# Whole-tile weight grouping in the linear layers, and a regrouped final output store

A Trainium2 kernel in Tile, reviewed for correctness before it was run.

## The reference

~~~python
import math
import jax, jax.numpy as jnp
from jax import lax
import numpy as np
D_MODEL = 2048
BATCH = 1
SEQ = 256
DEPTH = 2
GRID_W = 64
CTX_LEN = 256
N_MLA_HEADS = 8
Q_RANK = 512
KV_RANK = 256
QK_NOPE = 128
QK_ROPE = 64
V_HEAD = 128
QK_HEAD = QK_NOPE + QK_ROPE
ATTN_SCALE = QK_HEAD ** -0.5
MLA_IN = Q_RANK + KV_RANK + QK_ROPE
MLA_OUT = N_MLA_HEADS * V_HEAD
Q_BLOCK = 128
ROPE_AXIS = QK_ROPE // 2
ROPE_FREQS = ROPE_AXIS // 2
ROPE_THETA = 10000.0
POOL_WIDTH = D_MODEL // 2
POOL_WINDOWS = (2, 4, 8, 16)
POOL_GROUPS = len(POOL_WINDOWS)
POOL_GROUP = POOL_WIDTH // POOL_GROUPS
IN_WIDTH = MLA_IN + POOL_WIDTH
EVEN_MIX_WIDTH = MLA_OUT + POOL_WIDTH
FOURIER_GROUPS = 4
FOURIER_GROUP = D_MODEL // FOURIER_GROUPS
D_FF = 4 * D_MODEL
EPS = 1e-6
N_EVEN = (DEPTH + 1) // 2
N_ODD = DEPTH // 2
kernel_name = 'hybrid_mla_pool_fourier_dit'
def rmsnorm(x, g):
    xf = x.astype(jnp.float32)
    y = xf * lax.rsqrt(jnp.mean(xf * xf, axis=-1, keepdims=True) + EPS)
    return (y * g.astype(jnp.float32)).astype(x.dtype)
def modulate(h, shift, scale):
    return h * (1 + scale) + shift
def axial_rope_tables(n):
    rows = n // GRID_W
    r = jnp.broadcast_to(jnp.arange(rows, dtype=jnp.float32)[:, None], (rows, GRID_W)).reshape(n)
    col = jnp.broadcast_to(jnp.arange(GRID_W, dtype=jnp.float32)[None, :], (rows, GRID_W)).reshape(n)
    inv = ROPE_THETA ** (-2.0 * jnp.arange(ROPE_FREQS, dtype=jnp.float32) / ROPE_AXIS)
    ang = jnp.stack([r[:, None] * inv, col[:, None] * inv], axis=1)
    ang = jnp.broadcast_to(ang[:, :, None, :], (n, 2, 2, ROPE_FREQS)).reshape(n, QK_ROPE)
    return jnp.cos(ang), jnp.sin(ang)
def rotate_half_axial(x):
    xr = x.reshape(x.shape[:-1] + (2, 2, ROPE_FREQS))
    return jnp.concatenate([-xr[..., 1:, :], xr[..., :1, :]], axis=-2).reshape(x.shape)
def apply_rope(x, cos, sin):
    return x * cos + rotate_half_axial(x) * sin
def mla_queries(p, q_norm, w_uq):
    b, n, _ = p.shape
    q = (rmsnorm(p[..., :Q_RANK], q_norm) @ w_uq).reshape(b, n, N_MLA_HEADS, QK_HEAD)
    return q[..., :QK_NOPE], q[..., QK_NOPE:]
def mla_keys(p, kv_norm, w_ukv):
    b, n, _ = p.shape
    kv_lat = p[..., Q_RANK:Q_RANK + KV_RANK]
    k_rope = p[..., Q_RANK + KV_RANK:MLA_IN]
    kv = (rmsnorm(kv_lat, kv_norm) @ w_ukv).reshape(b, n, N_MLA_HEADS, QK_NOPE + V_HEAD)
    return kv[..., :QK_NOPE], k_rope, kv[..., QK_NOPE:]
def attend(qn, qr, kn, kr, v):
    s = jnp.einsum('bqhd,bkhd->bhqk', qn, kn) + jnp.einsum('bqhr,bkr->bhqk', qr, kr)
    p = jax.nn.softmax(s.astype(jnp.float32) * ATTN_SCALE, axis=-1).astype(v.dtype)
    return jnp.einsum('bhqk,bkhd->bqhd', p, v)
def latent_attention(qn, qr, kn, kr, v):
    b, n, h, _ = qn.shape
    nb = n // Q_BLOCK
    def to_blocks(t):
        return jnp.moveaxis(t.reshape((b, nb, Q_BLOCK) + t.shape[2:]), 1, 0)
    out = lax.map(lambda qs: attend(qs[0], qs[1], kn, kr, v), (to_blocks(qn), to_blocks(qr)))
    return jnp.moveaxis(out, 0, 1).reshape(b, n, h * V_HEAD)
def multiscale_pool(u, w_pool, pool_scale):
    b, n, _ = u.shape
    ug = u.reshape(b, n, POOL_GROUPS, POOL_GROUP).astype(jnp.float32)
    cs = jnp.concatenate([jnp.zeros((b, 1, POOL_GROUPS, POOL_GROUP), jnp.float32),
                          jnp.cumsum(ug, axis=1)], axis=1)
    t = jnp.arange(n)
    means = []
    for gi, w in enumerate(POOL_WINDOWS):
        lo = jnp.clip(t - w // 2, 0, n)
        hi = jnp.clip(t + w // 2, 0, n)
        cg = cs[:, :, gi]
        means.append((cg[:, hi] - cg[:, lo]) / (hi - lo).astype(jnp.float32)[None, :, None])
    pooled = (jnp.stack(means, axis=2) - ug).astype(u.dtype)
    y = jnp.einsum('bngc,gcd->bngd', pooled, w_pool)
    return y.reshape(b, n, POOL_WIDTH) * pool_scale
def even_mixer(hx, hc, w_in, q_norm, w_uq, kv_norm, w_ukv, w_pool, pool_scale, w_out, cos, sin, ctx_out):
    px = hx @ w_in
    pc = hc @ w_in
    qn, qr = mla_queries(px, q_norm, w_uq)
    kn, kr, v = mla_keys(px, kv_norm, w_ukv)
    ckn, ckr, cv = mla_keys(pc, kv_norm, w_ukv)
    qr = apply_rope(qr, cos[:, None, :], sin[:, None, :])
    kr = apply_rope(kr, cos, sin)
    kn_all = jnp.concatenate([ckn, kn], axis=1)
    kr_all = jnp.concatenate([ckr, kr], axis=1)
    v_all = jnp.concatenate([cv, v], axis=1)
    attn_x = latent_attention(qn, qr, kn_all, kr_all, v_all)
    pool_x = multiscale_pool(px[..., MLA_IN:], w_pool, pool_scale)
    yx = jnp.concatenate([attn_x, pool_x], axis=-1) @ w_out
    if not ctx_out:
        return yx, None
    b, l, _ = hc.shape
    cqn, cqr = mla_queries(pc, q_norm, w_uq)
    attn_c = attend(cqn, cqr, ckn, ckr, cv).reshape(b, l, MLA_OUT)
    pool_c = multiscale_pool(pc[..., MLA_IN:], w_pool, pool_scale)
    yc = jnp.concatenate([attn_c, pool_c], axis=-1) @ w_out
    return yx, yc
def fourier_mixer(h, w_out):
    b, n, _ = h.shape
    hg = h.astype(jnp.float32).reshape(b, n, FOURIER_GROUPS, FOURIER_GROUP)
    f = jnp.fft.fftn(hg, axes=(1, 3), norm='ortho').real
    return f.reshape(b, n, D_MODEL).astype(h.dtype) @ w_out
def sq_relu_mlp(h, w1, w2):
    return jnp.square(jax.nn.relu(h @ w1)) @ w2
def setup_inputs(seed: int = 0) -> dict:
    key = jax.random.key(seed)
    ks = jax.random.split(key, 20)
    def nrm(k, shape, scale):
        return jax.random.normal(k, shape, jnp.float32) * scale
    return {
        'x': nrm(ks[0], (BATCH, SEQ, D_MODEL), 1.0),
        'c': nrm(ks[1], (BATCH, D_MODEL), 1.0),
        'ctx': nrm(ks[2], (BATCH, CTX_LEN, D_MODEL), 1.0),
        'c_ctx': nrm(ks[3], (D_MODEL,), 1.0),
        'w_mod': nrm(ks[4], (DEPTH, D_MODEL, 6 * D_MODEL), 0.5 * D_MODEL ** -0.5),
        'b_mod': nrm(ks[5], (DEPTH, 6 * D_MODEL), 0.02),
        'norm1': 1.0 + nrm(ks[6], (DEPTH, D_MODEL), 0.05),
        'norm2': 1.0 + nrm(ks[7], (DEPTH, D_MODEL), 0.05),
        'w_in': nrm(ks[8], (N_EVEN, D_MODEL, IN_WIDTH), D_MODEL ** -0.5),
        'q_norm': 1.0 + nrm(ks[9], (N_EVEN, Q_RANK), 0.05),
        'w_uq': nrm(ks[10], (N_EVEN, Q_RANK, N_MLA_HEADS * QK_HEAD), Q_RANK ** -0.5),
        'kv_norm': 1.0 + nrm(ks[11], (N_EVEN, KV_RANK), 0.05),
        'w_ukv': nrm(ks[12], (N_EVEN, KV_RANK, N_MLA_HEADS * (QK_NOPE + V_HEAD)), KV_RANK ** -0.5),
        'w_pool': nrm(ks[13], (N_EVEN, POOL_GROUPS, POOL_GROUP, POOL_GROUP), POOL_GROUP ** -0.5),
        'pool_scale': 1.0 + nrm(ks[14], (N_EVEN, POOL_WIDTH), 0.1),
        'w_out_even': nrm(ks[15], (N_EVEN, EVEN_MIX_WIDTH, D_MODEL), EVEN_MIX_WIDTH ** -0.5),
        'w_out_odd': nrm(ks[16], (N_ODD, D_MODEL, D_MODEL), D_MODEL ** -0.5),
        'w_mlp1': nrm(ks[17], (DEPTH, D_MODEL, D_FF), D_MODEL ** -0.5),
        'w_mlp2': nrm(ks[18], (DEPTH, D_FF, D_MODEL), D_FF ** -0.5),
        'final_norm': 1.0 + nrm(ks[19], (D_MODEL,), 0.05),
    }
def reference(x, c, ctx, c_ctx, w_mod, b_mod, norm1, norm2, w_in, q_norm, w_uq, kv_norm, w_ukv,
              w_pool, pool_scale, w_out_even, w_out_odd, w_mlp1, w_mlp2, final_norm):
    n = x.shape[1]
    cos, sin = axial_rope_tables(n)
    cos = cos.astype(x.dtype)
    sin = sin.astype(x.dtype)
    for l in range(DEPTH):
        last = l == DEPTH - 1
        even = l % 2 == 0
        i = l // 2
        mod_x = (jax.nn.silu(c) @ w_mod[l] + b_mod[l])[:, None, :]
        sh1, sc1, g1, sh2, sc2, g2 = jnp.split(mod_x, 6, axis=-1)
        hx = modulate(rmsnorm(x, norm1[l]), sh1, sc1)
        need_ctx = (not last) or even
        if need_ctx:
            mod_c = jax.nn.silu(c_ctx) @ w_mod[l] + b_mod[l]
            csh1, csc1, cg1, csh2, csc2, cg2 = jnp.split(mod_c, 6, axis=-1)
            hc = modulate(rmsnorm(ctx, norm1[l]), csh1, csc1)
        if even:
            yx, yc = even_mixer(hx, hc, w_in[i], q_norm[i], w_uq[i], kv_norm[i], w_ukv[i],
                                w_pool[i], pool_scale[i], w_out_even[i], cos, sin, not last)
        else:
            yx = fourier_mixer(hx, w_out_odd[i])
            yc = None if last else fourier_mixer(hc, w_out_odd[i])
        x = x + g1 * yx
        x = x + g2 * sq_relu_mlp(modulate(rmsnorm(x, norm2[l]), sh2, sc2), w_mlp1[l], w_mlp2[l])
        if not last:
            ctx = ctx + cg1 * yc
            ctx = ctx + cg2 * sq_relu_mlp(modulate(rmsnorm(ctx, norm2[l]), csh2, csc2),
                                          w_mlp1[l], w_mlp2[l])
    return rmsnorm(x, final_norm)
_drawn_inputs = setup_inputs
def setup_inputs(seed=0):
    import zlib
    import numpy as np
    out = dict(_drawn_inputs(seed))
    spreads = {}
    factors = {'ctx': 5.174,
     'norm1': 3.855,
     'q_norm': 8.0,
     'w_uq': 2.997,
     'kv_norm': 8.0,
     'pool_scale': 2.755,
     'norm2': 4.68}
    for name, (base, spread) in spreads.items():
        noise = np.random.default_rng([zlib.crc32(name.encode()), seed]).standard_normal(out[name].shape)
        drawn = base * np.exp(spread * noise) if base else spread * noise
        out[name] = __import__('jax').numpy.asarray(drawn.astype(out[name].dtype))
    for name, factor in factors.items():
        out[name] = (out[name] * factor).astype(out[name].dtype)
    return out
~~~

## The kernel before

This version passed the check below.

~~~python
import math
from contextlib import ExitStack
import numpy as np
import concourse.bass as bass
import concourse.tile as tile
from concourse import mybir
from concourse._compat import with_exitstack
F32 = mybir.dt.float32
F32R = mybir.dt.float32r
AF = mybir.ActivationFunctionType
ALU = mybir.AluOpType
AX = mybir.AxisListType
P = 128
T = 256
D = 2048
NB = D // P
DFF = 8192
NH = 8
NP = NH // 2
QR = 512
KVR = 256
EPS = 1e-6
FIRST = T / math.sqrt(T * 512)
SCALE = 192 ** -0.5
WINDOWS = (2, 4, 8, 16)
LATE = 2
V_N1 = (0, 16)
V_N2 = (32, 48)
V_FN = 64
V_QN = 80
V_KN = 84
V_PS = 86
V_BM = (94, 190)
V_END = 286
@with_exitstack
def hybrid_dit(ctx: ExitStack, tc: tile.TileContext, xT, ctxT, c2, cb_in, vecs, wmod_s, wmod0, wmod1,
               w_kq, w_pl, w_uq, w_ukv, w_pool, w_oe, w_oo, w1, w2,
               rope, band, ident_in, sel_in, dftc, dftn, out):
    nc = tc.nc
    ctx.enter_context(tc.manual_schedule(engines={mybir.EngineType.SP, mybir.EngineType.PE}))
    cp = ctx.enter_context(tc.tile_pool(name="cp", bufs=1))
    wp = ctx.enter_context(tc.tile_pool(name="wp", bufs=6))
    hp = ctx.enter_context(tc.tile_pool(name="hp", bufs=6))
    ap = ctx.enter_context(tc.tile_pool(name="ap", bufs=36))
    sp = ctx.enter_context(tc.tile_pool(name="sp", bufs=8))
    sq = ctx.enter_context(tc.tile_pool(name="sq", bufs=2))
    tp = ctx.enter_context(tc.tile_pool(name="tp", bufs=4))
    pp = ctx.enter_context(tc.tile_pool(name="pp", bufs=8, space=bass.MemoryType.PSUM))
    def unit(name="u"):
        return ap.tile([P, 512], F32R, name=name, tag="a")
    def funit(name="fu"):
        return ap.tile([P, 512], F32, name=name, tag="a")
    def scr(name="s"):
        return sp.tile([P, T], F32, name=name, tag="s")
    def stat(name):
        return sq.tile([P, T], F32, name=name, tag="st")
    def bank(name="mm"):
        return pp.tile([P, 512], F32, name=name, tag="mm")
    def tiny(n, name="t"):
        return tp.tile([P, 16], F32, name=name, tag=name)[:, :n]
    def half(b, i):
        return b[:, i * T:(i + 1) * T]
    def mm(o, l, r, start, stop):
        nc.tensor.matmul(o, l, r, start=start, stop=stop, skip_group_check=True)
    todo, late = [], []
    pace = [0.0, 0.0]
    whole = set()
    def mod_vector(l, which, norm=None):
        src = wmod0[which - 2] if l == 0 else wmod1[which]
        for j in range(NB):
            todo.append((l, which, norm, j, src[j]))
    def mod_step():
        l, which, norm, j, src = todo.pop(0)
        w = wp.tile([P, 2048], F32, name="W", tag="W")
        nc.sync.dma_start(w, src)
        late.append((w, l, which, norm, j))
    def mod_sums():
        while late:
            w, l, which, norm, j = late.pop(0)
            nc.vector.scalar_tensor_tensor(w, w, 1.0, cb, ALU.mult, ALU.mult,
                                           accum_out=mods[l][:, which, j:j + 1])
            if j == NB - 1:
                whole.add((l, which))
                v = mods[l][:, which]
                b = V_BM[l] + which * NB
                nc.vector.tensor_tensor(v, v, vec[:, b:b + NB], ALU.add)
                if norm is not None:
                    scales(mods[l], which, norm)
    def mod_rest():
        while todo:
            mod_step()
            mod_sums()
        mod_sums()
        pace[1] = 0.0
    def load(src, n=2048):
        mod_sums()
        w = wp.tile([P, 2048], F32, name="W", tag="W")
        nc.sync.dma_start(w[:, :n], src)
        pace[1] += pace[0]
        while pace[1] >= 1 and todo:
            pace[1] -= 1
            mod_step()
        return w
    def split(w, lo, n, nn):
        h = hp.tile([P, 1024], F32R, name="H", tag="H")
        l = hp.tile([P, 1024], F32R, name="L", tag="L")
        nc.scalar.copy(h[:, :n], w[:, lo:lo + n])
        nc.vector.tensor_tensor(l[:, :n], w[:, lo:lo + n], h.bitcast(F32)[:, :n], ALU.subtract)
        return [(h[:, i:i + nn], l[:, i:i + nn]) for i in range(0, n, nn)]
    def split_act(u, src, n=T):
        nc.scalar.copy(u[:, :n], src)
        nc.vector.tensor_tensor(u[:, n:2 * n], src, u.bitcast(F32)[:, :n], ALU.subtract)
    def split_pair(h, l, src):
        nc.scalar.copy(h, src)
        nc.vector.tensor_tensor(l, src, h.bitcast(F32), ALU.subtract)
    def wide(ps, wts, j, acts, first, last):
        js = slice(j * P, (j + 1) * P)
        n = len(wts)
        for k, (h, l) in enumerate(wts):
            mm(ps, h[:, js], acts[k], first and k == 0, False)
            mm(ps[:, T:], l[:, js], acts[k][:, :T], False, last and k == n - 1)
    def wides(outs, wts, acts, first, last, done):
        n = len(wts)
        for j, ps in enumerate(outs):
            for k, (h, _) in enumerate(wts):
                mm(ps, h[:, j * P:(j + 1) * P], acts[k], first and k == 0, False)
        for j, ps in enumerate(outs):
            for k, (_, l) in enumerate(wts):
                mm(ps[:, T:], l[:, j * P:(j + 1) * P], acts[k][:, :T], False, last and k == n - 1)
            if last:
                done(j)
    def narrow(o, wts, j, acts, first, last):
        js = slice(j * P, (j + 1) * P)
        n = len(wts)
        for k, (h, l) in enumerate(wts):
            mm(o, h[:, js], acts[k][:, :T], first and k == 0, False)
            mm(o, h[:, js], acts[k][:, T:], False, False)
            mm(o, l[:, js], acts[k][:, :T], False, last and k == n - 1)
    def plain(o, wts, j, acts, first, last):
        js = slice(j * P, (j + 1) * P)
        n = len(wts)
        for k, w in enumerate(wts):
            mm(o, w[:, js], acts[k], first and k == 0, last and k == n - 1)
    def linear(tiles, acts, evac, nb=4, slim=False, drain=False):
        own = slim and drain
        if own:
            ps = [half(bank(), 0) for _ in range(nb)]
        elif slim:
            banks = [bank() for _ in range(nb // 2)]
            ps = [half(banks[j // 2], j % 2) for j in range(nb)]
        else:
            ps = [bank() for _ in range(nb)]
        for i, (srcs, k0) in enumerate(tiles):
            for s, src in enumerate(srcs):
                w = load(src)
                final = i == len(tiles) - 1
                for k in (0, 2):
                    wts = split(w, k * 512, 1024, 512)
                    first, last = i == 0 and k == 0, final and k == 2
                    part = acts[k0 + k:k0 + k + 2]
                    whole_tile = not slim and i > 0 and not (drain and final)
                    if whole_tile and k == 0:
                        held = wts
                        yield
                        continue
                    if whole_tile:
                        wts, part = held + wts, acts[k0:k0 + 4]
                    if drain and final:
                        if k == 0:
                            held = wts
                            yield
                            continue
                        wts, part = held + wts, acts[k0:k0 + 4]
                    elif not slim:
                        wides(ps[4 * s:4 * s + 4], wts, part, first, last,
                              lambda j: evac(4 * s + j, ps[4 * s + j]))
                        yield
                        continue
                    for j in range(4):
                        o = ps[4 * s + j]
                        if slim:
                            narrow(o, wts, j, part, first and (own or j % 2 == 0), last and (own or j % 2 == 1))
                        else:
                            wide(o, wts, j, part, first, last)
                        if last and (own or not slim):
                            evac(4 * s + j, o)
                        elif last and j % 2:
                            evac(4 * s + j - 1, ps[4 * s + j - 1])
                            evac(4 * s + j, o)
                    yield
    def run(steps):
        for _ in steps:
            pass
    def weave(main, filler):
        for n in main:
            for _ in range(n):
                next(filler, None)
        run(filler)
    def sumsq(acc, src, first):
        if first:
            nc.scalar.square(acc, src)
        else:
            q = scr("q")
            nc.scalar.square(q, src)
            nc.vector.tensor_tensor(acc, acc, q, ALU.add)
    def token_sums(ps, src, n, first, last, nb=2):
        for b in range(nb):
            mm(ps[:, b:b + 1], src[:, b * P:(b + 1) * P], ones[n], first and b == 0, last and b == nb - 1)
    def rstd(ps, nb=2, first=False):
        v, s, r, a = (tiny(4, m)[:, :nb] for m in ("va", "sd", "rr", "nw"))
        if first:
            nc.scalar.activation(s, ps[:, :nb], AF.Sqrt, bias=eps)
        nc.vector.tensor_scalar(v, ps[:, :nb], EPS, None, ALU.add)
        if not first:
            nc.scalar.activation(s, v, AF.Sqrt)
        nc.vector.reciprocal(r, s)
        nc.vector.tensor_tensor(a, r, r, ALU.mult)
        nc.vector.scalar_tensor_tensor(a, a, -0.5, v, ALU.mult, ALU.mult)
        nc.vector.scalar_tensor_tensor(r, a, 1.5, r, ALU.add, ALU.mult)
        return r
    def awake(acts, n):
        if n:
            o = bank("wk")
            for i in range(n):
                mm(o, acts[i][:, :P], acts[i], i == 0, i == n - 1)
    def rstd_of(parts, acts=(), n=0):
        ps = bank("var")
        for i, a in enumerate(parts):
            if i == 1:
                awake(acts, n)
            token_sums(ps, a, D, i == 0, i == len(parts) - 1)
        return rstd(ps, 2, len(parts) > 1)
    def spread(r, nb=2):
        o = bank("rb")
        for b in range(nb):
            d = scr("dg")[:, :P]
            nc.vector.tensor_scalar(d, ident, r[:, b:b + 1], None, ALU.mult)
            mm(o[:, b * P:(b + 1) * P], one, d, True, True)
        return o[:, :nb * P]
    def modulated(src, r, scol, bcol):
        u = unit("h")
        t = scr("xr")
        nc.vector.scalar_tensor_tensor(t, src, scol, r, ALU.mult, ALU.mult)
        nc.scalar.activation(u[:, :T], t, AF.Identity, bias=bcol)
        nc.vector.scalar_tensor_tensor(u[:, T:], t, bcol, u.bitcast(F32)[:, :T], ALU.add, ALU.subtract)
        return u
    def scales(m, which, norm, lo=0, n=NB):
        v = m[:, which, lo:lo + n]
        nc.vector.scalar_tensor_tensor(v, v, 1.0, vec[:, norm + lo:norm + lo + n], ALU.add, ALU.mult)
    def renorm(acc, l, wsc, wsh, acts):
        assert (l, wsc) in whole and (l, wsh) in whole
        r = rstd_of(acc, acts, 5)
        awake(acts, 6)
        r = spread(r)
        awake(acts, 8)
        return [modulated(x[:, i], r, mods[l][:, wsc, i:i + 1], mods[l][:, wsh, i:i + 1]) for i in range(NB)]
    c2s = cp.tile([P, 32], F32, name="c2s")
    nc.sync.dma_start(c2s, c2)
    one = cp.tile([P, P], F32, name="one")
    nc.gpsimd.memset(one, 1.0)
    own = cp.tile([P, 2], F32, name="own")
    nc.gpsimd.memset(own, 0.0)
    nc.gpsimd.memset(own[:64, 0:1], 1.0)
    nc.gpsimd.memset(own[64:, 1:2], 1.0)
    eps = cp.tile([P, 1], F32, name="eps")
    nc.gpsimd.memset(eps, EPS)
    ones = {}
    for n in (D, QR, KVR):
        ones[n] = cp.tile([P, 1], F32, name=f"ones{n}")
        nc.gpsimd.memset(ones[n], 1.0 / n)
    vec = cp.tile([P, V_END], F32, name="vec")
    ident = cp.tile([P, P], F32, name="ident")
    sel = cp.tile([P, 2], F32, name="sel")
    cb = cp.tile([P, D], F32, name="cb")
    x = cp.tile([P, NB, T], F32, name="x")
    mods = [cp.tile([P, 6, NB], F32, name=f"mods{l}") for l in range(2)]
    cmod = cp.tile([P, 2, NB], F32, name="cmod")
    def column(i):
        return vec[:, i:i + 1]
    csil = cp.tile([P, 2, NB], F32, name="csil")
    nc.scalar.activation(csil.rearrange("p a b -> p (a b)"), c2s, AF.Silu)
    cstf = funit("cstf").rearrange("p (k s) -> p k s", s=32)
    nc.gpsimd.memset(cstf, 0.0)
    nc.vector.tensor_copy(cstf[:, :, 0], csil[:, 0])
    nc.vector.tensor_copy(cstf[:, :, 1], csil[:, 1])
    def start_tile(row, g, which, kh):
        w = load(wmod_s[which * 8 + g, kh])
        o = half(row, 1 - which)
        for kb in range(8):
            j = 32 * (kb % 4)
            mm(o[j:j + 32], cstf[:, 8 * kh + kb, :], w[:, kb * T:(kb + 1) * T],
               which == 1 and kh == 0 and kb < 4, which == 0 and kh == 1 and kb > 3)
    def start_columns(row, g):
        rs = funit("rows")
        nc.scalar.copy(rs, row)
        tr = bank("mtr")
        for which in (1, 0):
            for j in range(2):
                i = 2 * which + j
                lo = (1 - which) * T + j * P
                mm(tr[:, 2 * i:2 * i + 2], rs[:, lo:lo + P], sel, True, True)
        trv = tr[:, :8].rearrange("p (w j s) -> p w j s", w=2, s=2)
        b = vec[:, V_BM[0]:V_BM[0] + 2 * NB].rearrange("p (w n) -> p w n", n=NB)[:, :, 2 * g:2 * g + 2]
        for m, s in ((cmod, 1), (mods[0], 0)):
            nc.vector.tensor_tensor(m[:, 0:2, 2 * g:2 * g + 2], trv[:, :, :, s], b, ALU.add)
            scales(m, 1, V_N1[0], 2 * g, 2)
    qa = [bank(f"qa{i}") for i in range(2)]
    ka = [bank(f"ka{i}") for i in range(3)]
    pu0 = [bank(f"pu{tb}") for tb in range(2)]
    hx, hc, cx = [], [], []
    def by_token(us, k, h, l):
        for tb in range(2):
            ts, tl = slice(tb * P, (tb + 1) * P), slice(T + tb * P, T + (tb + 1) * P)
            mm(us[tb], hx[k][:, ts], h, k == 0, False)
            mm(us[tb], hx[k][:, ts], l, False, False)
            mm(us[tb], hx[k][:, tl], h, False, k == NB - 1)
    def latents(g, wkq):
        ks = (2 * g, 2 * g + 1)
        def keys(s, u, k, h, l):
            for j in range(3):
                js = slice(j * P, (j + 1) * P)
                o = half(ka[j], s)
                mm(o, h[:, js], u[:, :T], k == 0 and s == 1, False)
                mm(o, h[:, js], u[:, T:], False, False)
                mm(o, l[:, js], u[:, :T], False, k == NB - 1 and s == 0)
        for k in ks:
            hx.append(modulated(x[:, k], rx, mods[0][:, 1, k:k + 1], mods[0][:, 0, k:k + 1]))
            if k % 2 == 0:
                kv = split(wkq, 0, 768, 384)
        wq = split(wkq, 768, 1024, 512)
        for n, k in enumerate(ks):
            keys(1, hx[k], k, *kv[n])
            for j in range(4):
                narrow(half(qa[j // 2], j % 2), wq[n:n + 1], j, hx[k:k + 1], k == 0 and j % 2 == 0,
                       k == NB - 1 and j % 2 == 1)
            yield
        for k in ks:
            hc.append(modulated(cx[k // 2][:, k % 2], rc, cmod[:, 1, k:k + 1], cmod[:, 0, k:k + 1]))
        for n, k in enumerate(ks):
            keys(0, hc[k], k, *kv[n])
        yield
    def pooling_input(g):
        pl = split(wpl[g // 2], 1024 * (g % 2), 1024, 512)
        for n in range(2):
            by_token(pu0, 2 * g + n, *pl[n])
            yield
    def chain(*parts):
        for p in parts:
            yield from p
    accs = [stat("accx"), stat("accc")]
    wide_ = hp.tile([P, 1024], F32, name="sqx", tag="L")
    for i in range(0, NB, 4):
        v = x[:, i:i + 4]
        nc.sync.dma_start(v, xT[:, i:i + 4])
        v = v.rearrange("p a b -> p (a b)")
        if i == 0:
            nc.scalar.square(wide_, v)
        else:
            q = hp.tile([P, 1024], F32, name="sq", tag="H")
            nc.scalar.square(q, v)
            nc.vector.tensor_tensor(wide_, wide_, q, ALU.add)
    nc.vector.tensor_tensor(wide_[:, :512], wide_[:, :512], wide_[:, 512:], ALU.add)
    nc.vector.tensor_tensor(accs[0], wide_[:, :T], wide_[:, T:2 * T], ALU.add)
    nc.sync.dma_start(vec, vecs)
    nc.sync.dma_start(sel, sel_in)
    nc.sync.dma_start(ident, ident_in)
    rxc = funit("rxc")
    rx, rc = half(rxc, 0), half(rxc, 1)
    nc.scalar.copy(rx, spread(rstd_of(accs[:1])))
    def context():
        acc = hp.tile([P, 512], F32, name="sqc", tag="L")
        for i in range(0, NB, 2):
            cx.append(funit("cx").rearrange("p (a b) -> p a b", b=T))
            nc.sync.dma_start(cx[-1], ctxT[:, i:i + 2])
            v = cx[-1].rearrange("p a b -> p (a b)")
            if i == 0:
                nc.scalar.square(acc, v)
            else:
                q = hp.tile([P, 512], F32, name="sq", tag="H")
                nc.scalar.square(q, v)
                nc.vector.tensor_tensor(acc, acc, q, ALU.add)
        nc.vector.tensor_tensor(accs[1], acc[:, :T], acc[:, T:2 * T], ALU.add)
        nc.scalar.copy(rc, spread(rstd_of(accs[1:])))
    wpl = []
    lat = iter(())
    for g in range(8):
        row = bank("mrow")
        for which in (1, 0):
            for kh in range(2):
                start_tile(row, g, which, kh)
            next(lat, None)
        wkq = load(w_kq[g], 1792)
        if g in (0, 2, 5, 7):
            wpl.append(load(w_pl[0, len(wpl)]))
        start_columns(row, g)
        run(lat)
        lat = latents(g, wkq)
        if g == 0:
            next(lat)
            next(lat)
            run(pooling_input(0))
            context()
        elif g == 7:
            lat = chain(lat, pooling_input(6), pooling_input(7))
        elif g != 4:
            lat = chain(lat, pooling_input(g if g < 4 else g - 1))
    nc.sync.dma_start(cb, cb_in)
    nc.scalar.activation(cb, cb, AF.Silu)
    run(lat)
    ropet = funit("ropet")
    nc.sync.dma_start(ropet.rearrange("p (a b) -> p a b", b=T), rope)
    bandt = [funit(f"band{i}") for i in range(4)]
    for i in range(4):
        nc.sync.dma_start(bandt[i], band[:, i])
    mod_vector(0, 2)
    mod_vector(0, 4, V_N2[0])
    mod_vector(0, 3)
    pace[0] = 1.75
    mixed = []
    def residual(l, which, stats, slim=False):
        def at(ng):
            def evac(j, ps):
                i = 4 * ng + j
                if (l, which) not in whole:
                    mod_sums()
                assert (l, which) in whole
                g = mods[l][:, which, i:i + 1]
                if not slim:
                    t = scr("rt")
                    nc.scalar.mul(t, half(ps, 1), g)
                nc.vector.scalar_tensor_tensor(x[:, i], ps[:, :T], g, x[:, i], ALU.mult, ALU.add)
                if not slim:
                    nc.vector.tensor_tensor(x[:, i], x[:, i], t, ALU.add)
                if stats is not None and i < NB - LATE:
                    sumsq(stats[0], x[:, i], i == 0)
                elif stats is not None:
                    stats.append(scr("late"))
                    nc.scalar.square(stats[-1], x[:, i])
                if stats is not None and (l, which) == (1, 5) and i < NB - LATE:
                    nc.scalar.mul(x[:, i], x[:, i], column(V_FN + i))
            return evac
        return at
    def pooling():
        ut = [[funit("ut") for hf in range(2)] for tb in range(2)]
        for tb in range(2):
            nc.scalar.copy(ut[tb][0], pu0[tb])
        us = [bank(f"pu{tb}") for tb in range(2)]
        for kt in range(4):
            w = load(w_pl[1, kt])
            for i in range(2):
                for n, (h, l) in enumerate(split(w, 1024 * i, 1024, 512)):
                    by_token(us, 4 * kt + 2 * i + n, h, l)
                yield
        for tb in range(2):
            nc.scalar.copy(ut[tb][1], us[tb])
        yield
        pooled = []
        for g in range(4):
            ps = bank("pl")
            for j in range(2):
                fs = slice((g % 2) * T + j * P, (g % 2) * T + (j + 1) * P)
                for tb in range(2):
                    mm(half(ps, j), ut[tb][g // 2][:, fs], half(bandt[g], tb), j == 0 and tb == 0, j == 1 and tb == 1)
            pooled.append(funit("pl"))
            nc.scalar.copy(pooled[g], ps)
            if g % 2:
                yield
        w = load(w_pool)
        for g in range(4):
            ps = bank("po")
            for j in range(2):
                plain(half(ps, j), [w[:, k * 256:(k + 1) * 256] for k in (2 * g, 2 * g + 1)], j,
                      [half(pooled[g], 0), half(pooled[g], 1)], j == 0, j == 1)
            for j in range(2):
                u = unit("mx")
                sc, o = column(V_PS + 2 * g + j), half(ps, j)
                nc.scalar.mul(u[:, :T], o, sc)
                nc.vector.scalar_tensor_tensor(u[:, T:], o, sc, u.bitcast(F32)[:, :T], ALU.mult, ALU.subtract)
                mixed.append(u)
            if g % 2:
                yield
        for ng in range(4):
            yield from linear([((w_oe[ng, kt],), 4 * kt - 8) for kt in (2, 3)], mixed,
                              residual(0, 2, None, True)(ng), 4, True)
    attn = []
    def rotary(s):
        r = scr("rot")
        nc.vector.stream_shuffle(r, s, list(range(16, 32)) + list(range(16)))
        nc.vector.tensor_tensor(s, s, half(ropet, 0), ALU.mult)
        nc.vector.tensor_tensor(r, r, half(ropet, 1), ALU.mult)
        nc.vector.tensor_tensor(s, s, r, ALU.add)
    def attention():
        squares = []
        for b in ka[:2] + qa:
            squares.append(funit("lq"))
            nc.scalar.square(squares[-1], b)
        yield 1
        var = bank("var")
        for j in range(2):
            token_sums(var, squares[j], KVR, j == 0, j == 1, 4)
        sk = rstd(var, 4)
        var = bank("var")
        for j in range(4):
            token_sums(var, half(squares[2 + j // 2], j % 2), QR, j == 0, j == 3)
        sq_ = rstd(var)
        yield 1
        rk, rq = funit("rk"), scr("rq")
        nc.scalar.copy(rk, spread(sk, 4))
        nc.scalar.copy(rq, spread(sq_))
        kvh, kvl, ql = [], [], []
        for j in range(2):
            f = funit("kvf")
            nc.vector.scalar_tensor_tensor(f, ka[j], column(V_KN + j), rk, ALU.mult, ALU.mult)
            kvh.append(unit("kvh"))
            kvl.append(unit("kvl"))
            split_pair(kvh[j], kvl[j], f)
        for j in range(4):
            f = scr("ql")
            nc.vector.scalar_tensor_tensor(f, half(qa[j // 2], j % 2), column(V_QN + j), rq,
                                           ALU.mult, ALU.mult)
            ql.append(unit("qls"))
            split_act(ql[j], f)
        kr = funit("kr")
        nc.scalar.copy(kr, ka[2])
        rotary(half(kr, 1))
        krh, krl = unit("krh"), unit("krl")
        split_pair(krh, krl, kr)
        yield 2
        def project(pr):
            w = load(w_ukv[pr], 1024)
            wkv = split(w, 0, 1024, 512)
            kn, vt = [], []
            for j in range(2):
                js = slice(j * P, (j + 1) * P)
                ps = bank("kn")
                for k in range(2):
                    h, l = wkv[k]
                    mm(ps, h[:, js], kvh[k], k == 0, False)
                    mm(ps, h[:, js], kvl[k], False, False)
                    mm(ps, l[:, js], kvh[k], False, k == 1)
                kn.append((unit("knh"), unit("knl")))
                split_pair(*kn[j], ps)
            w = load(w_uq[pr], 1536)
            wuq = split(w, 0, 768, 384) + split(w, 768, 768, 384)
            ps = bank("qr")
            narrow(half(ps, 0), wuq, 2, ql, True, True)
            f = scr("qr")
            nc.scalar.copy(f, half(ps, 0))
            rotary(f)
            qr = (unit("qrh"), unit("qrl"))
            for j in range(2):
                nc.scalar.mul(half(qr[0], j), f, own[:, j:j + 1])
                nc.vector.scalar_tensor_tensor(half(qr[1], j), f, own[:, j:j + 1], half(qr[0], j).bitcast(F32),
                                               ALU.mult, ALU.subtract)
            ps = bank("qn")
            for j in range(2):
                narrow(half(ps, j), wuq, j, ql, j == 0, j == 1)
            qn = (unit("qnh"), unit("qnl"))
            split_pair(*qn, ps)
            for tb in range(2):
                ps = bank("v")
                for i in range(2):
                    ts = slice((2 * tb + i) * P, (2 * tb + i + 1) * P)
                    for k in range(2):
                        h, l = wkv[k]
                        mm(half(ps, i), kvh[k][:, ts], h[:, T:], k == 0 and i == 0, False)
                        mm(half(ps, i), kvl[k][:, ts], h[:, T:], False, False)
                        mm(half(ps, i), kvh[k][:, ts], l[:, T:], False, k == 1 and i == 1)
                vt.append(funit("v"))
                nc.scalar.copy(vt[tb], ps)
            return qn, qr, kn, vt
        def scores(head):
            (qn, qr, kn, vt), j = head
            got = []
            for qb in range(2):
                ps = bank("sc")
                qs = slice(j * T + qb * P, j * T + (qb + 1) * P)
                for (qh, ql_), (kh, kl) in ((qn, kn[j]), (qr, (krh, krl))):
                    mm(ps, qh[:, qs], kh, kh is kn[j][0], False)
                    mm(ps, qh[:, qs], kl, False, False)
                    mm(ps, ql_[:, qs], kh, False, kh is krh)
                mx, sm, rs = tiny(1, "mx"), tiny(1, "sm"), tiny(1, "rc")
                nc.vector.reduce_max(mx, ps, axis=AX.X)
                nc.vector.tensor_scalar(mx, mx, -SCALE, None, ALU.mult)
                p = funit("p")
                nc.scalar.activation(p, ps, AF.Exp, bias=mx, scale=SCALE, accum_out=sm)
                nc.vector.reciprocal(rs, sm)
                nc.scalar.mul(p, p, rs)
                got.append(p)
            return got
        def turned(ps_):
            us = []
            for kk in range(2):
                tr = bank("tr")
                for i in range(2):
                    for qb in range(2):
                        kb = 2 * kk + i
                        nc.tensor.transpose(tr[:, i * T + qb * P:i * T + (qb + 1) * P],
                                            ps_[qb][:, kb * P:(kb + 1) * P], ident)
                us.append(funit("pu"))
                nc.scalar.copy(us[-1], tr)
            return us
        def values(head, us):
            (qn, qr, kn, vt), j = head
            ps = bank("pv")
            o = half(ps, 0)
            for kb in range(4):
                vs = slice((kb % 2) * T + j * P, (kb % 2) * T + (j + 1) * P)
                mm(o, vt[kb // 2][:, vs], half(us[kb // 2], kb % 2), kb == 0, kb == 3)
            a = unit("at")
            split_act(a, o)
            attn.append(a)
        pair = project(0)
        yield 1
        p = scores((pair, 0))
        yield 2
        for h in range(NH):
            us = turned(p)
            head = (pair, h % 2)
            if h < NH - 1:
                if h % 2:
                    pair = project(h // 2 + 1)
                    yield 1
                p = scores((pair, (h + 1) % 2))
            else:
                yield 1
            values(head, us)
            yield 2
    weave(attention(), pooling())
    acc = [stat("acc0")]
    for ng in range(4):
        run(linear([((w_oe[ng, kt],), 4 * kt) for kt in (0, 1)], attn, residual(0, 2, acc, True)(ng), 4, True, ng == 3))
    mod_rest()
    pace[0] = 0.0
    h = renorm(acc, 0, 4, 3, attn)
    def mlp(l, h, acc, paces):
        count = [0]
        def paced(steps):
            for i, _ in enumerate(steps):
                if i % 2:
                    count[0] += 1
                    pace[0] = next(p for n, p in paces if count[0] < n)
        for ch in range(4):
            hid = []
            def evac(j, ps):
                b, s = scr("b"), scr("g")
                nc.scalar.copy(b, half(ps, 1))
                nc.vector.tensor_tensor(s, half(ps, 0), b, ALU.add)
                r, f = scr("rl"), scr("hd")
                nc.scalar.activation(r, s, AF.Relu)
                nc.scalar.square(f, r)
                u = unit("hid")
                split_act(u, f)
                hid.append(u)
            for ng in range(4):
                paced(linear([((w1[l, 4 * ch + ng, kt],), 4 * kt) for kt in range(4)], h, evac))
            for ng in range(4):
                end = ch == 3 and ng == 3
                paced(linear([((w2[l, ch, ng, kt],), 4 * kt) for kt in range(4)], hid,
                             residual(l, 5, acc if ch == 3 else None, end)(ng), 4, end, end))
    mod_vector(0, 5)
    mod_vector(1, 1, V_N1[1])
    mod_vector(1, 0)
    mod_vector(1, 2)
    mod_vector(1, 4, V_N2[1])
    mod_vector(1, 3)
    acc = [stat("acc1")]
    mlp(0, h, acc, ((7, 0.0), (18, 1.5), (126, 0.7), (999, 0.0)))
    wc = load(dftc)
    cw = []
    for i in range(4):
        cw.append((unit("ch"), unit("cl")))
        split_pair(*cw[i], wc[:, i * 512:(i + 1) * 512])
    wn = load(dftn, 1024)
    assert (1, 1) in whole and (1, 0) in whole
    h = []
    for i in range(NB):
        u, g = unit("h"), mods[1][:, 1, i:i + 1]
        nc.scalar.mul(u[:, :T], x[:, i], g)
        nc.vector.scalar_tensor_tensor(u[:, T:], x[:, i], g, u.bitcast(F32)[:, :T], ALU.mult, ALU.subtract)
        h.append(u)
    pos = []
    freq = []
    shifts = tiny(12, "sft")
    def tables(r):
        for i in range(4):
            u, w, c = unit("pos"), wn[:, i * T:(i + 1) * T], r[:, i % 2:i % 2 + 1]
            nc.scalar.mul(u[:, :T], w, c)
            nc.vector.scalar_tensor_tensor(u[:, T:], w, c, u.bitcast(F32)[:, :T], ALU.mult, ALU.subtract)
            pos.append(u)
    def shifted():
        ps = bank("sf")
        for o, lo, m in ((ps[:, :4], 0, P), (ps[:, 4:8], P, P), (ps[:1, 8:12], T, 1)):
            for k in range(4):
                mm(o, wc[:, k * 512 + lo:k * 512 + lo + m], mods[1][:, 0, k:NB:4], lo == 0 and k == 0, k == 3)
        nc.scalar.mul(shifts[:, :8], ps[:, :8], FIRST)
        nc.scalar.mul(shifts[:, 8:12], ps[:, :4], FIRST)
        nc.scalar.mul(shifts[:1, 8:12], ps[:1, 8:12], FIRST)
    def channels(g):
        st = []
        for th in range(2):
            hs, ls = slice(th * P, (th + 1) * P), slice(T + th * P, T + (th + 1) * P)
            ps = bank("f1")
            for k in range(4):
                u = h[4 * g + k]
                wh, wl = cw[k]
                mm(ps, u[:, hs], wh, k == 0, False)
                mm(ps, u[:, hs], wl, False, False)
                mm(ps, u[:, ls], wh, False, k == 3)
            ah = hp.tile([P, 640], F32R, name="ah", tag="H")
            al = hp.tile([P, 640], F32R, name="al", tag="L")
            nc.scalar.copy(ah[:, :512], ps)
            nc.scalar.copy(ah[:, 513:640], ps[:, 1:P])
            nc.scalar.copy(ah[:, 512:513], ps[:, 256:257])
            nc.vector.tensor_tensor(al[:, :512], ps, ah.bitcast(F32)[:, :512], ALU.subtract)
            nc.vector.tensor_copy(al[:, 513:640], al.bitcast(F32)[:, 1:P])
            nc.vector.tensor_copy(al[:, 512:513], al.bitcast(F32)[:, 256:257])
            nc.vector.memset(ah.bitcast(F32)[:, 256:257], 0.0)
            nc.vector.memset(al.bitcast(F32)[:, 256:257], 0.0)
            st.append((ah, al))
        return st
    def positions(st):
        def part(o, lo, which, first):
            for th in range(2):
                ah, al = st[th]
                u = pos[2 * which + th]
                ls = slice(lo, lo + P)
                mm(o, ah[:, ls], u[:, :T], first and th == 0, False)
                mm(o, ah[:, ls], u[:, T:], False, False)
                mm(o, al[:, ls], u[:, :T], False, th == 1)
        p0, p1, pm = bank("p0"), bank("p1"), bank("pm")
        part(half(p0, 0), 0, 0, True)
        part(half(p0, 1), 256, 1, False)
        part(half(pm, 0), 512, 0, True)
        part(half(p1, 0), 128, 0, True)
        part(half(p1, 1), 384, 1, False)
        q0, q1 = scr("q0"), scr("q1")
        nc.scalar.copy(q0, half(p0, 1))
        nc.scalar.copy(q1, half(p1, 1))
        g = len(freq) // 4
        for a, b, op, c in ((p0, q0, ALU.subtract, 0), (p1, q1, ALU.subtract, 4), (pm, q0, ALU.add, 8),
                            (p1, q1, ALU.add, 4)):
            f = scr("ff")
            nc.vector.tensor_tensor(f, half(a, 0), b, op)
            nc.vector.tensor_tensor(f[:, :1], f[:, :1], shifts[:, c + g:c + g + 1], ALU.add)
            freq.append(unit("fr"))
            split_act(freq[-1], f)
    st = [channels(0)]
    r = rstd_of(acc)
    tables(r)
    st.append(channels(1))
    shifted()
    for g in range(2, 4):
        st.append(channels(g))
        positions(st[g - 2])
    positions(st[2])
    st = st[3]
    acc = [stat("acc2")]
    for ng in range(4):
        steps = linear([((w_oo[ng, kt],), 4 * kt) for kt in range(4)], freq, residual(1, 2, acc, ng == 3)(ng),
                       4, ng == 3, ng == 3)
        if ng == 0:
            for _ in range(4):
                next(steps)
            positions(st)
        run(steps)
    mod_rest()
    h = renorm(acc, 1, 4, 3, freq)
    mod_vector(1, 5)
    acc = [stat("acc3")]
    mlp(1, h, acc, ((9, 0.0), (999, 1.7)))
    r = rstd_of(acc)
    for i in range(NB - LATE, NB):
        nc.scalar.mul(x[:, i], x[:, i], column(V_FN + i))
    r = spread(r)
    for i in range(0, NB, 2):
        o = funit("o").rearrange("p (a b) -> p a b", b=T)
        nc.vector.tensor_tensor(o, x[:, i:i + 2], r[:, None, :].to_broadcast([P, 2, T]), ALU.mult)
        nc.sync.dma_start(out[:, i:i + 2], o)
def _cols(v):
    return v.reshape(-1, P).T
def _pack(w, nn=512, nk=4):
    k, n = w.shape
    t = w.reshape(k // (P * nk), nk, P, n // nn, nn).transpose(3, 0, 2, 1, 4)
    return np.ascontiguousarray(t).reshape(n // nn, k // (P * nk), P, nk * nn)
def _tables():
    n = np.arange(T)
    inv = 10000.0 ** (-2.0 * np.arange(16) / 32)
    inv = inv.astype(np.float32)
    ang = np.concatenate([np.tile((n // 64)[:, None].astype(np.float32) * inv, (1, 2)),
                          np.tile((n % 64)[:, None].astype(np.float32) * inv, (1, 2))], 1)
    sign = np.tile(np.repeat([-1.0, 1.0], 16), 2)
    rope = np.stack([np.tile(np.cos(ang).T, (2, 1)), np.tile((np.sin(ang) * sign).T, (2, 1))], 1)
    band = []
    for w in WINDOWS:
        lo, hi = np.clip(n - w // 2, 0, T), np.clip(n + w // 2, 0, T)
        m = ((n[:, None] >= lo) & (n[:, None] < hi)) / (hi - lo) - np.eye(T)
        band.append(m.reshape(2, P, T).transpose(1, 0, 2).reshape(P, 2 * T))
    band = np.stack(band, 1)
    c = np.arange(512)[:, None].astype(np.float64)
    k = np.arange(512)[None]
    dft = np.where(k <= 256, np.cos(2 * np.pi * ((c * k) % 512) / 512),
                   np.sin(2 * np.pi * ((c * (k - 256)) % 512) / 512))
    dftc = dft.reshape(4, P, 512).transpose(1, 0, 2).reshape(P, 2048)
    a = 2 * np.pi * (np.outer(n, n) % T) / T
    s = 1.0 / math.sqrt(T * 512)
    dftn = np.stack([np.cos(a) * s, np.sin(a) * s]).reshape(2, 2, P, T).transpose(2, 0, 1, 3).reshape(P, 1024)
    sel = np.zeros((P, 2))
    sel[0::32, 0] = sel[1::32, 1] = 1
    return [np.ascontiguousarray(t, dtype=np.float32) for t in (rope, band, np.eye(P), sel, dftc, dftn)]
def _layout(x, c, ctx, c_ctx, w_mod, b_mod, norm1, norm2, w_in, q_norm, w_uq, kv_norm, w_ukv,
            w_pool, pool_scale, w_out_even, w_out_odd, w_mlp1, w_mlp2, final_norm):
    a = {}
    a["xT"] = x[0].T.reshape(NB, P, T).transpose(1, 0, 2)
    a["ctxT"] = ctx[0].T.reshape(NB, P, T).transpose(1, 0, 2)
    a["c2"] = np.concatenate([_cols(c[0]), _cols(c_ctx)], 1)
    a["cb"] = np.broadcast_to(c, (P, D))
    a["vecs"] = np.concatenate([_cols(v) for v in (
        norm1[0], norm1[1], norm2[0], norm2[1], final_norm, q_norm[0], kv_norm[0], pool_scale[0],
        b_mod[0], b_mod[1])], 1)
    a["wmod_s"] = _pack(w_mod[0][:, :2 * D], T, 8)
    a["wmod0"] = w_mod[0][:, 2 * D:].T.reshape(4, NB, P, D)
    a["wmod1"] = w_mod[1].T.reshape(6, NB, P, D)
    wi = w_in[0]
    a["w_kq"] = np.concatenate([
        _pack(np.concatenate([wi[:, 512:832], wi[:, 768:832]], 1), 384, 2)[0], _pack(wi[:, :512], 512, 2)[0]], 2)
    a["w_pl"] = _pack(wi[:, 832:])
    uq = w_uq[0].reshape(QR, NP, 2, 192)
    uq = np.concatenate([uq[..., :128].reshape(QR, NP, 256), uq[..., 128:].reshape(QR, NP, 128)], 2)
    a["w_uq"] = _pack(uq.reshape(QR, NP * 384), 384)[:, 0]
    ukv = w_ukv[0].reshape(KVR, NP, 2, 2, 128).transpose(0, 1, 3, 2, 4).reshape(KVR, NP * 512)
    a["w_ukv"] = _pack(ukv, 512, 2)[:, 0]
    a["w_pool"] = w_pool[0].reshape(8, P, 256).transpose(1, 0, 2).reshape(P, 2048)
    a["w_oe"] = _pack(w_out_even[0])
    f = np.arange(P)
    perm = np.concatenate([g * 512 + np.concatenate([f, P + f, np.where(f == 0, 256, 512 - f), 384 - f])
                           for g in range(4)])
    a["w_oo"] = _pack(w_out_odd[0][perm])
    a["w1"] = np.stack([_pack(w_mlp1[l]) for l in range(2)])
    a["w2"] = np.stack([np.stack([_pack(w_mlp2[l][i * D:(i + 1) * D]) for i in range(4)]) for l in range(2)])
    for name, t in zip(("rope", "band", "ident", "sel", "dftc", "dftn"), _tables()):
        a[name] = t
    return {n: np.ascontiguousarray(t) for n, t in a.items()}
def kernel(**inputs):
    import concourse.bacc as _bacc
    from concourse.bass_utils import run_bass_kernel_spmd as _run
    arrays = _layout(**{n: np.asarray(t) for n, t in inputs.items()})
    nc = _bacc.Bacc("TRN2", target_bir_lowering=False, num_devices=1)
    args = [nc.dram_tensor(f"in_{n}", t.shape, mybir.dt.from_np(t.dtype), kind="ExternalInput").ap()
            for n, t in arrays.items()]
    args.append(nc.dram_tensor("out_t", (P, NB, T), F32, kind="ExternalOutput").ap())
    with tile.TileContext(nc) as tc:
        hybrid_dit(tc, *args)
    r = _run(nc, [{f"in_{n}": t for n, t in arrays.items()}], core_ids=[0])
    got = r.results[0]["out_t"].reshape(P, NB, T)
    return np.ascontiguousarray(got.transpose(1, 0, 2).reshape(D, T).T).reshape(1, T, D)
~~~

## The change

In its non-slim calls, `linear` already holds the first half of a weight tile and multiplies all four k-blocks together for every tile after the first. The change extends this to the first tile, giving the tensor engine longer runs of matmuls per group. A new `fresh` flag keeps the half-tile order where the activations are still being produced: the first MLP group and the first `w_oo` group. The last loop now stores one block, then pairs, then one block, so the first store starts earlier and the last one is shorter.

~~~diff
--- before.py
+++ after.py
@@ -140,9 +140,9 @@
         js = slice(j * P, (j + 1) * P)
         n = len(wts)
         for k, w in enumerate(wts):
             mm(o, w[:, js], acts[k], first and k == 0, last and k == n - 1)
-    def linear(tiles, acts, evac, nb=4, slim=False, drain=False):
+    def linear(tiles, acts, evac, nb=4, slim=False, drain=False, fresh=False):
         own = slim and drain
         if own:
             ps = [half(bank(), 0) for _ in range(nb)]
         elif slim:
@@ -157,9 +157,9 @@
                 for k in (0, 2):
                     wts = split(w, k * 512, 1024, 512)
                     first, last = i == 0 and k == 0, final and k == 2
                     part = acts[k0 + k:k0 + k + 2]
-                    whole_tile = not slim and i > 0 and not (drain and final)
+                    whole_tile = not slim and (i > 0 or not fresh) and not (drain and final)
                     if whole_tile and k == 0:
                         held = wts
                         yield
                         continue
@@ -652,9 +652,9 @@
                 u = unit("hid")
                 split_act(u, f)
                 hid.append(u)
             for ng in range(4):
-                paced(linear([((w1[l, 4 * ch + ng, kt],), 4 * kt) for kt in range(4)], h, evac))
+                paced(linear([((w1[l, 4 * ch + ng, kt],), 4 * kt) for kt in range(4)], h, evac, fresh=ch + ng == 0))
             for ng in range(4):
                 end = ch == 3 and ng == 3
                 paced(linear([((w2[l, ch, ng, kt],), 4 * kt) for kt in range(4)], hid,
                              residual(l, 5, acc if ch == 3 else None, end)(ng), 4, end, end))
@@ -757,9 +757,9 @@
     st = st[3]
     acc = [stat("acc2")]
     for ng in range(4):
         steps = linear([((w_oo[ng, kt],), 4 * kt) for kt in range(4)], freq, residual(1, 2, acc, ng == 3)(ng),
-                       4, ng == 3, ng == 3)
+                       4, ng == 3, ng == 3, ng == 0)
         if ng == 0:
             for _ in range(4):
                 next(steps)
             positions(st)
@@ -772,12 +772,12 @@
     r = rstd_of(acc)
     for i in range(NB - LATE, NB):
         nc.scalar.mul(x[:, i], x[:, i], column(V_FN + i))
     r = spread(r)
-    for i in range(0, NB, 2):
-        o = funit("o").rearrange("p (a b) -> p a b", b=T)
-        nc.vector.tensor_tensor(o, x[:, i:i + 2], r[:, None, :].to_broadcast([P, 2, T]), ALU.mult)
-        nc.sync.dma_start(out[:, i:i + 2], o)
+    for i, n in [(0, 1)] + [(i, 2) for i in range(1, NB - 1, 2)] + [(NB - 1, 1)]:
+        o = funit("o").rearrange("p (a b) -> p a b", b=T)[:, :n]
+        nc.vector.tensor_tensor(o, x[:, i:i + n], r[:, None, :].to_broadcast([P, n, T]), ALU.mult)
+        nc.sync.dma_start(out[:, i:i + n], o)
 def _cols(v):
     return v.reshape(-1, P).T
 def _pack(w, nn=512, nk=4):
     k, n = w.shape
~~~

## The check

The check is the build for the chip, then a run in the instruction-level simulator with its race detector on. The run must end, and the outputs must be finite and agree with the reference within bounds. The ways it can end:

A. it passes
B. a data race: two accesses to the same memory (SBUF, PSUM or DRAM) that nothing orders, a PSUM bank conflict among them
C. a semaphore race: a wait that different increments can meet, or an increment or clear that is not ordered with a wait and can change what the wait sees
D. deadlock or hang: instructions wait on each other for ever, whether the build finds the cycle, the simulator stops, or the run times out
E. NaN or inf turns up in an output or on the way
F. wrong values: finite, but they differ from the reference by more than the check allows
G. a read of memory that was never written or still holds another tile's data, or an access out of bounds
H. the build refuses the kernel: no space, an operand or instruction that the hardware rules do not allow, or a check of the builder such as low-precision accumulation
I. the chip stops the program with an error

## The review, before the run

**Least trusted place: the start flag of the newly held first tile.** In `linear`, the line `first, last = i == 0 and k == 0, final and k == 2` is unchanged.

For a non-slim, non-fresh call at `i == 0`, `whole_tile` is now true. At `k == 0` the code sets `held = wts`, yields and continues, so no matmul is issued while `first` is True. At `k == 2`, `wts, part = held + wts, acts[k0:k0 + 4]` gathers all four k-blocks, but `first` is False. `wides` then issues `mm(ps, ..., first and k == 0, False)` with start False. Later tiles never had start, so the whole group runs without one. `skip_group_check=True` silences the check on this.

Affected calls:
- `w1` for every (ch, ng) except (0, 0), in both layers.
- `w2` for every group except the slim last one (ch 3, ng 3).
- `w_oo` for ng 1 and 2.

**What the banks hold.** The Trainium skill's PSUM page says that a matmul without the first flag adds where the written bit is set and overwrites where it is clear. It also says that reads and writes by the other engines never change those bits. Each `wk` bank was written in all its columns by `awake`, so its bits are set.

Assume the slots rotate. The layer-0 `renorm` uses var, wk, wk, rb, wk. The fresh group (0, 0) takes the next four banks, and group (0, 1) gets wk, wk, rb, wk. A wk bank holds `attn^T attn` over 5 to 8 heads. With v near 8 in standard deviation (`kv_norm` times 8), off-diagonal entries are near 1.6e3 and the diagonal is 4e4 or more.

**Size of the error.** Hidden values are squared, and each bank carries its old sum forward.
- ch 0: pre-activation near 1.6e3, hidden near 3e6, `w2` sum near 1e6 left in the banks.
- ch 1: pre-activation near 1e6, hidden near 1e12, `w2` sum near 6e11.
- ch 2: hidden near 4e23, `w2` sum near 3e23.
- ch 3: the square is near 1e47, past the fp32 maximum.

`nc.scalar.square(f, r)` then gives inf, and the subtraction in `split_act` makes inf − inf = NaN. That reaches `x` and the output.

If slot choice avoids the wk banks, growth starts near 6 and layer 0 may stay finite near 1e13. Layer 1 could then overflow or end merely wrong.

The simulator could instead refuse the accumulation onto an earlier tile's bytes. However, the passing version already writes second halves of banks with start False over old bytes whose bits are clear. A blanket refusal of such matmuls therefore does not exist.

**Checked and found safe**
- Slim calls: `whole_tile` is False, so their flags are as before. The drain-and-final branch is only reached with `i > 0`.
- Fresh calls: (0, 0) of each MLP and `w_oo` ng 0 keep `first` at `k == 0`.
- Argument order: `4, ng == 3, ng == 3, ng == 0` maps to nb, slim, drain, fresh.
- Yields: still two per tile, so `paced` counts and the four `next(steps)` before `positions(st)` are unchanged.
- Split buffers: a held tile needs two H and two L of the six slots each, as later tiles already did.
- Banks: four per non-slim group out of eight, unchanged. Evacuation still follows the last matmul of each bank, so no bank conflict is added.
- Activations: in code order, non-fresh groups come after all of `h`, `hid` or `freq` has been produced.
- Final store: blocks 0, then 1–2 through 13–14, then 15 cover all 16 once. `[:, :n]` matches `to_broadcast([P, n, T])` and `out[:, i:i + n]`.
- Semaphores are all generated, and no manual wait changed.

**Chances:** A 3%, B 1%, C 1%, D 1%, E 43%, F 28%, G 20%, H 2%, I 1%.

Forecast: E

## The result

The version read memory that it had not written, or went out of bounds.

~~~text
RuntimeError: Attempt to read data for psum tensor mm_4278 (id: 133) accessed memory that's potentially conflicting with
  - wk_3958 (line 58, id: 126)
~~~

## The repair

A later version passed the same check. Against the failing version:

~~~diff
--- before.py
+++ after.py
@@ -165,6 +165,7 @@
                         continue
                     if whole_tile:
                         wts, part = held + wts, acts[k0:k0 + 4]
+                        first = i == 0
                     if drain and final:
                         if k == 0:
                             held = wts
~~~

## Why

**The fault.** `linear` computes the start flag in one line, which the change left alone: `first, last = i == 0 and k == 0, final and k == 2`. The change turned `whole_tile` on for the first tile through `(i > 0 or not fresh)`.

For a call that is neither slim nor fresh, the first tile now goes as follows:
- At `k == 0`, `first` is True. The code stores `held = wts`, yields and continues, so no matmul is issued.
- At `k == 2`, `first` is recomputed and is False. `wts, part = held + wts, acts[k0:k0 + 4]` restores the four weight blocks and activations, but not the flag.
- `wides` then issues `mm(ps, h[:, j * P:(j + 1) * P], acts[k], first and k == 0, False)` with start False.

Later tiles have `i > 0` and never start a group. Each of the four accumulation groups therefore has no starting matmul.

**From there to the message.** The first affected call in code order is the `w1` group `ng == 1` of chunk 0 in layer 0. All earlier `linear` calls are slim, and `ng == 0` is fresh.

A `wk` tile comes only from `awake`, which does work only inside `renorm`, just before the MLP. Its matmuls `mm(o, acts[i][:, :P], acts[i], i == 0, i == n - 1)` write all 128 partitions and 512 columns, so every written bit of that bank is set.

The Trainium skill's page "PSUM — Partial Sum Buffer" says a matmul without the first flag adds where the bit is set. Adding means reading the old contents. When an `mm` tile takes a slot that held `wk`, its first matmul reads the bytes of the earlier tile. That matches "Attempt to read data for psum tensor mm_4278" and the conflict with "wk_3958".

`renorm` takes var, wk, wk, rb, wk; the fresh group takes the next four banks and group `ng == 1` the four after them. Counting the `bank()` calls of the whole kernel from 1, the second `wk` of the layer-0 `renorm` is number 126 and the first bank of group `ng == 1` is number 133. Those are the two ids in the message. Strict rotation over eight slots would have put that bank on number 125, the first `wk`, so the slots were not handed out in strict rotation.

The version before also issues start-False matmuls into second halves of banks and passed. There, a starting matmul on the first half has cleared the bits of the whole bank, so the write overwrites and reads nothing old.

**The repair.** The single added line, `first = i == 0` under `if whole_tile:`, sets the flag again when the held tile is issued. On the first tile the first of the eight matmuls per bank (four with the high parts, then four with the low parts) now starts the group, clears the bits and overwrites. On later tiles it stays False, as before. This cures the fault: the product no longer depends on old bank contents.

The `fresh` parameter, the two calls that pass it, and the new final store loop are unchanged by the repair and passed with it. They are not part of the fault, although `fresh` decides which calls are exposed.

**Not settled.** The message does not name the reading instruction, and the loop trip is inferred from the match of its ids with the count above. The accumulating matmul fits best, because an evacuation after an ordinary overwrite would read the tile's own data. The actual slot order is not printed. The values an unchecked run would give were not run.

## On a chip

It would do harm: by the skill's PSUM page, a matmul without the first flag adds onto stale sums where the written bit is set, and the chip raises no error. The affected layers would return wrong numbers. How wrong, and whether they would overflow, was not run.

## The review in hindsight

The review named the cause exactly: the unchanged `first` line, the held half tile, the start-False group, and even the `wk` banks under group (0, 1). It chose the wrong letter, E at 43% against G at 20%.

The step that went wrong is "However, the passing version already writes second halves of banks with start False over old bytes whose bits are clear. A blanket refusal of such matmuls therefore does not exist." The sentence is true but does not cover this case. With clear bits the matmul overwrites and reads nothing; with set bits it reads what lies there. The review had itself written "so its bits are set", so the passing version said nothing about whether such a read is refused.

Order also pointed to G. The stale read comes at the first non-fresh group of chunk 0 in layer 0. The inf that the review derives needs the square in chunk 3, many groups later. The run stopped at the refused read, so the long magnitude estimate mattered only if every earlier read was allowed.

## What to carry to other kernels

When a loop is changed to hold part of its work and issue it on a later pass, recompute every flag that was tied to the skipped pass, the accumulation start flag above all. The `mm` helper passes `skip_group_check=True`, and the message shown complains of a read, not of a missing start, so trace the start flag of every group by hand. A start-False matmul onto set written bits is a read of whatever the bank last held; onto cleared bits it is a plain write. A passing example of the second kind says nothing about the first.
